# A change to a kernel

A Trainium2 kernel in raw Bass. Each change is traced through the code before it is run; then its result is given, and at the end why.

## The inputs

From the reference program:

~~~python
D_MODEL = 1024
BATCH = 1
SEQ = 256
DEPTH = 1
GRID_W = 64
CTX_LEN = 256
N_MIXERS = 2
CONV_WIDTH = 3
GLA_HEADS = 4
GLA_DK_TOT = D_MODEL // 2
GLA_DV_TOT = D_MODEL
GLA_DK = GLA_DK_TOT // GLA_HEADS
GLA_DV = GLA_DV_TOT // GLA_HEADS
GLA_GATE_RANK = 16
GLA_TAU = 16.0
GLA_CHUNK = 64
D_FF = -(-8 * D_MODEL // (3 * 256)) * 256
N_ADA = 6
EPS = 1e-6
DEPTH_2 = 2
D_FF_2 = 2816
N_NORMS = 6
HEAD_DIM = 64
CONV_CH = 512
CONV_K = 31
SWA_HQ = 8
SWA_HKV = 2
SWA_G = SWA_HQ // SWA_HKV
WINDOW = 128
BLK = 128
FOX_H = 16
AB_IN = 2 * CONV_CH + SWA_HQ * HEAD_DIM + 2 * SWA_HKV * HEAD_DIM
AB_OUT = CONV_CH + SWA_HQ * HEAD_DIM
FOX_IN = 3 * FOX_H * HEAD_DIM + FOX_H
FOX_OUT = FOX_H * HEAD_DIM
NEG = -1e30
_drawn_inputs = setup_inputs
def setup_inputs(seed=0):
    out = dict(first_inputs(seed))
    for name, value in second_inputs(seed + 1).items():
        if name != "x":
            out[name + "_2"] = value
    return out
def setup_inputs(seed=0):
    import zlib
    import numpy as np
    out = dict(_drawn_inputs(seed))
    spreads = {}
    factors = {'norm1_g': 3.016, 'norm2_g': 6.493, 'conv_ln_b_2': 2.976}
    for name, (base, spread) in spreads.items():
        noise = np.random.default_rng([zlib.crc32(name.encode()), seed]).standard_normal(out[name].shape)
        drawn = base * np.exp(spread * noise) if base else spread * noise
        out[name] = __import__('jax').numpy.asarray(drawn.astype(out[name].dtype))
    for name, factor in factors.items():
        out[name] = (out[name] * factor).astype(out[name].dtype)
    return out
~~~

## The kernel

This version passes the check below. Parts that the changes do not touch are left out, as marked.

~~~python
from contextlib import ExitStack
import concourse.bass as bass
from concourse import mybir
ALU = mybir.AluOpType
ACT = mybir.ActivationFunctionType
F32 = mybir.dt.float32
F32R = mybir.dt.float32r
AX_X = mybir.AxisListType.X
P = 128
SEQ = 256
TOKT = SEQ // P
D = 1024
KT = D // P
# ... lines 14 to 19 left out
FCH = 256
# ... lines 21 to 25 left out
CONV_K = 31
CCT = CONV_CH // P
DH = 64
SWA_HQ = 8
SWA_HKV = 2
FOX_H = 16
# ... lines 32 to 38 stand in the diff
for _s in range(8):
    BASE[_s] = _n
# ... lines 41 to 53 stand in the diff
C_CONVW, C_CB, C_LNG, C_LNB, C_PRE = 0, 24, 28, 32, 36
C_G1 = C_PRE + 4 * 8
# ... lines 56 to 64 left out
TAPM = 8
# ... lines 66 to 72 left out
def x_count(b, t, h):
    return 4 * b + 2 * t + h + 1
# ... lines 75 to 78 left out
FINAL_EVENT = 2
# ... lines 80 to 89 left out
def block_program(nc, out, **w):
# ... lines 91 to 112 left out
    with ExitStack() as ctx:
        def sb(name, shape, dt=F32):
            return ctx.enter_context(nc.sbuf_tensor(name, shape, dt))
        def sem(name):
            return ctx.enter_context(nc.semaphore(name))
        ps = ctx.enter_context(nc.psum_tensor("ps", [P, 8, 512], F32))
# ... lines 119 to 123 left out
        xn = sb("xn", [P, TOKT, D])
        xT_pair = sb("xT_pair", [P, 2, KT, SEQ], F32R)
        xT_hi, xT_lo = xT_pair[:, 0, :, :], xT_pair[:, 1, :, :]
        yT_hi = sb("yT_hi", [P, KT, SEQ], F32R)
        yT_lo = sb("yT_lo", [P, KT, SEQ], F32R)
        act_pair = sb("act_pair", [P, 2 * TOKT, FCH])
        sil = act_pair[:, 0:TOKT, :]
        hid = act_pair[:, TOKT:2 * TOKT, :]
# ... lines 132 to 145 left out
        stat = sb("stat", [P, 3, 32])
# ... lines 147 to 152 left out
        def part(at, *shape):
# ... lines 154 to 203 left out
        zf_hi, zf_lo = [v[:, 4:8, :].rearrange("p k c -> p (k c)").rearrange("p (k c) -> p k c", k=KT) for v in (yT_hi, yT_lo)]
        zf_4 = part(7168, 4, SEQ)
        pT_fox = part(10240, 2, 2, 384)
        v_fox = tmp
        p_fox = xn[:, :, :].rearrange("p t d -> p (t d)")[:, 0:1536].rearrange(
            "p (b h s) -> p b h s", b=2, h=2)
# ... lines 210 to 216 stand in the diff
        e_sum = tmp[:, :, :].rearrange("p t d -> p (t d)").rearrange("p (e k c) -> p e k c", e=4, k=4)
        eT_hi, eT_lo = [v[:, :, :].rearrange("p k c -> p (k c)").rearrange("p (e k c) -> p e k c", e=4, k=4) for v in (yT_hi, yT_lo)]
# ... lines 219 to 224 left out
        raw_done = sem("raw_done")
        w_used = sem("w_used")
# ... lines 227 to 280 left out
        x_new = sem("x_new")
        xn_done = sem("xn_done")
        xT_ps = sem("xT_ps")
        xT_hi_ok = sem("xT_hi_ok")
        xT_ok = sem("xT_ok")
# ... lines 286 to 299 stand in the diff
        hT_hi_ok = sem("hT_hi_ok")
        hT_ok = sem("hT_ok")
# ... lines 302 to 318 left out
        yT_hi_ok = sem("yT_hi_ok")
# ... lines 320 to 358 left out
        def source(n):
# ... lines 360 to 372 stand in the diff
            return NCH * SEVEN.index(s) + i
        def sums_count(s):
            return 2 + SEVEN.index(s) + (s > AB)
# ... lines 376 to 401 left out
        block = ctx.enter_context(nc.Block())
        @block.sync
        def _(sp):
# ... lines 405 to 410 left out
            def columns(n, wd, k0, c0, width, kts=4):
                dst = raw[:, raw_slot(n), 0:kts * width].rearrange("p (k c) -> p k c", k=kts)
                h = kts // 2
                return [(dst[:, i:i + h, :], wd[:, k0 + i:k0 + i + h, c0:c0 + width]) for i in (0, h)]
            def pair_rows(n, wd, k):
                dst = raw[:, raw_slot(n), :].rearrange("p (k c) -> p k c", k=2)
                return [(dst[:, i:i + 1, :], wd[:, bass.ds(k + i, 1), :]) for i in range(2)]
            def up_unit(n, gate, up, k0, c0):
                dst = raw[:, raw_slot(n), :].rearrange("p (k h c) -> p k h c", k=4, h=2)
# ... lines 420 to 429 left out
            def load_seven(s):
                gate, up, down = ffn_weights(s)
                n = BASE[s]
                def chunk(o, c):
                    for h in range(2):
                        load(n + o + h, 0, up_unit(n + o + h, gate, up, 4 * h, c * FCH))
                def half_chunk(o, c, h):
                    load(n + o, 0, up_unit(n + o, gate, up, 4 * h, c * FCH))
                def down_rows(o, c):
                    load(n + o, 0, pair_rows(n + o, down, 2 * c))
                def block(i, p):
                    dst = (b_11, b_12, b_22, b_21)[i].rearrange("p (k c) -> p k c", k=4)
# ... lines 442 to 487 stand in the diff
                    if q == 3 and a == 1:
                        sp.wait_ge(xT_ps, 4)
                    for s in range(2):
                        sp.dma_start(quarter_raw[q][a][:, :, s, :], ada_1[:, 4 * a:4 * a + 4, s, q * QUARTER:(q + 1) * QUARTER])                            .then_inc(quarter_landed[q][a], 16)
            def load_mod(q):
                if q >= 4:
                    sp.wait_ge(mod_sum_ps, q - 3)
# ... lines 495 to 501 left out
            def load_conv(i):
                section, k0, half = conv_units[i]
# ... lines 504 to 506 left out
            def load_part(i, a):
                section, k0, half = conv_units[i]
                dst, src = columns(n + i, conv_in, k0, section * D + half * 512, 512)[a]
# ... lines 510 to 598 left out
        def _(pe):
# ... lines 600 to 689 left out
            def row_first(n, banks):
                row_part(n, 0, 0, banks)
                row_part(n, 0, 1, banks).then_inc(w_used, 1)
            def row_second(n, banks):
                row_part(n, 1, 0, banks).then_inc(up_tok0, 1)
                row_part(n, 1, 1, banks).then_inc(w_used, 1)
            def turn_rows(bank):
                for f in range(2):
                    for t in range(TOKT):
                        tr = pe.transpose(ps[:, bank, f * SEQ + t * P:f * SEQ + (t + 1) * P], hid[:, t, tok(f)], ident[:, :])
                tr.then_inc(hT_ps, 1)
            def turn_pair(bank, half):
                for f in range(2):
                    for t in range(TOKT):
                        tr = pe.transpose(ps[:, bank, f * SEQ + t * P:f * SEQ + (t + 1) * P], (u_2, s_5)[t][:, half * FCH + f * P:half * FCH + (f + 1) * P],
                                          ident[:, :])
                tr.then_inc(hT_ps, 1)
            def seven_part(n, a_hi, a_lo, bank, first):
# ... lines 708 to 718 left out
            def block_of(h, t):
                return [v[:, 4 * h:4 * h + 4, tok(t)] for v in (xT_hi, xT_lo)]
            def sum_of(e):
                return [v[:, e, :, :] for v in (eT_hi, eT_lo)]
            def seven(s):
                f, n = ffn_index(s), BASE[s]
                g = SEVEN.index(s)
                def down(o, i):
# ... lines 727 to 737 left out
                    for t in range(TOKT):
                        products(t, hT_hi, hi, i == 0)
                        pe.wait_ge(raw_done, n + o + 1)
                        products(t, hT_hi, lo, False)
# ... lines 742 to 763 stand in the diff
                    pe.wait_ge(gate2_done, KT)
                    pe.matmul(ps[:, bank, :], ones[:, :], gate2_acc[:, h * 512:(h + 1) * 512], start=True, stop=True).then_inc(ada_ps, 1)
                first_units(s, (0, 1))
                second_unit(s, 1)
                row_first(n + 2, (2, 3))
                pe.wait_ge(hid_done, 2 * row_count(s, 0) + 2)
# ... lines 770 to 825 stand in the diff
                    pe.wait_ge(ada_row_a, 3)
                turn_rows(1)
                down_part(last - 1, yT_hi, yT_lo, 2, 0, False, False, ks=(1,))
                pe.wait_ge(hT_ok, NCH * (f + 1))
                down_part(last, yT_hi, yT_lo, 0, 0, False, True).then_inc(y_tok0, 1)
                down_part(last - 1, yT_hi, yT_lo, 2, 1, False, False).then_inc(w_used, 1)
# ... lines 832 to 1199 left out
        def _(act):
# ... lines 1201 to 1261 left out
            def between(b, func=None):
# ... lines 1263 to 1290 left out
                elif s in UNSCALED:
# ... lines 1292 to 1304 left out
                    else:
# ... lines 1306 to 1315 left out
                        act.activation(stat[:, 1, c:c + 2], stat[:, 2, c:c + 2], ACT.Sqrt).then_inc(x_std, 2)
# ... lines 1317 to 1321 left out
            def quad_hi(n):
                p, q = QUAD_OF[n]
# ... lines 1324 to 1337 stand in the diff
                f, n = ffn_index(s), BASE[s]
                def gates(last, banks):
                    for t in range(TOKT):
# ... lines 1341 to 1347 stand in the diff
                        if t == 0:
                            act.wait_ge(up_tok0, row_count(s, c) + 1)
                        else:
                            act.wait_ge(w_used, n + o + 1)
                        act.activation(sil[:, t, :], ps[:, banks[t], 0:FCH], ACT.Silu, scale=factor(t)).then_inc(sil_done, 1)
                def turned(i, bank, dst=hT_hi[:, :, :]):
                    act.wait_ge(hT_ps, turn_count(s, i) + 1)
                    act.activation(dst, ps[:, bank, :].rearrange("p (f c) -> p f c", f=2), ACT.Copy).then_inc(hT_hi_ok, 1)
                def hi(*os):
                    for o in os:
                        if n + o in QUAD_OF:
# ... lines 1359 to 1374 stand in the diff
                    for h in range(first, last):
                        a = act.activation(alibi[:, h, :], alibi[:, SWA_HQ - 1, :], ACT.Copy, scale=-2.0 ** (-8.0 * (h + 1) / SWA_HQ))
                    if last == SWA_HQ:
                        a.then_inc(bias_built, 1)
                def factor(t):
                    return 1.0 if s == FFN0 else token_factor(s, t)
                def gate_row(h, bank):
                    if s != FFN0:
                        return
                    act.wait_ge(ada_ps, 4 + h)
                    act.activation(gate2_row[:, h * 512:(h + 1) * 512], ps[:, bank, :], ACT.Copy).then_inc(ada_row_a, 1)
                if s == FFN0:
                    act.wait_ge(gain_ok, 1)
# ... lines 1388 to 1461 stand in the diff
            act.dma_start(par_rows[C_B1:C_B1 + 16, 0, :], w["ada_b"][:, 0:2 * D].rearrange("l (r q) -> (l r) q", q=P)).then_inc(par_landed, 16)
            act.wait_ge(consts, 1)
            warm_up(ACT.Silu)
            act.wait_ge(c_ps, 1)
            act.activation(cond[:, :], ps[:, 5, 0:KT], ACT.Silu).then_inc(cond_ready, 1)
# ... lines 1467 to 1665 left out
            def distances(i):
                act.wait_ge(d_ps, i + 1)
                for g in range(2):
                    h = 2 * i + g
                    src = ps[:, g, 0:SEQ]
                    act.activation(decay[:, h, 0:P], src[:, 0:P], ACT.Identity, bias=zf[:, 6, h:h + 1])
                    a = act.activation(decay[:, h, P:3 * P], src, ACT.Identity, bias=zf[:, 6, 16 + h:17 + h])
                a.then_inc(d_raw_a, 1)
# ... lines 1674 to 1716 left out
        def _(dve):
# ... lines 1718 to 1768 left out
            def residual(b, t):
# ... lines 1770 to 1774 left out
                if b <= FFN0:
                    dve.wait_ge(w_used if t else y_tok0, weight_count(y_unit(b)) if t else b + 1)
                    dve.tensor_tensor(tmp[:, t, :], output(t), gate2_row if b else rows[:, 1, :], ALU.mult).then_inc(t_done, 1)
                    scale = 1.0
                else:
# ... lines 1780 to 1782 left out
                    scale = 1.0 if b in (AB, FOX) else 0.5
                dve.wait_ge(t_done, 2 * b + t + 1 - sum(q < (b, t) for q in QUICK))
                for h in range(2):
                    c = slice(h * 512, (h + 1) * 512)
                    o = dve.scalar_tensor_tensor(x[:, t, c], tmp[:, t, c], scale, x[:, t, c], ALU.mult, ALU.add)
                    o.then_inc(x_mid if b == FFN0 else x_new, 1)
            def joined_roots():
# ... lines 1790 to 1792 left out
                link(dve.tensor_scalar(stat[:, 1, c:c + 2], stat[:, 0, f:f + 2], EPS, EPS * EPS, ALU.mult, ALU.add))
                dve.tensor_tensor(stat[:, 2, c:c + 2], stat[:, 1, c:c + 2], stat[:, 0, c:c + 2], ALU.add).then_inc(both_sq, 1)
                dve.wait_ge(x_std, f + 2)
                dve.reciprocal(stat[:, 2, f:f + 2], stat[:, 1, f:f + 2]).then_inc(x_rstd, 2)
                dve.wait_ge(x_std, c + 2)
                dve.reciprocal(stat[:, 2, c:c + 2], stat[:, 1, c:c + 2]).then_inc(x_rstd, 2)
            def final_x(t):
                f = 2 * FINAL_EVENT + t
                for h in range(2):
                    c = slice(h * 512, (h + 1) * 512)
                    dve.tensor_scalar(x[:, t, c], xn[:, t, c], stat[:, 2, f:f + 1], None, ALU.mult).then_inc(x_new, 1)
            def norm_x(s, t):
                r = rms_x(x_event(s), t)
                dve.scalar_tensor_tensor(xn[:, t, :], x[:, t, :], r, rows[:, 0, :], ALU.mult, ALU.mult).then_inc(xn_done, 1)
            def turned_lo(s, t, halves=(0, 1)):
                for h in halves:
                    dve.wait_ge(xT_hi_ok, 4 * s + 2 * t + h + 1)
                    if s == FFN0:
# ... lines 1811 to 1863 left out
            def seven(s):
                f, n = ffn_index(s), BASE[s]
                g = SEVEN.index(s)
                def hidden(last, banks):
# ... lines 1868 to 1873 stand in the diff
                        dve.tensor_tensor(hid[:, t, :], ps[:, banks[t], FCH:2 * FCH], sil[:, t, :], ALU.mult).then_inc(hid_done, 1)
                def turned(i, bank, dst=hT_lo[:, :, :], hi=hT_hi[:, :, :]):
                    dve.wait_ge(hT_hi_ok, NCH * f + 1 + i)
                    dve.tensor_tensor(dst, ps[:, bank, :].rearrange("p (f c) -> p f c", f=2), hi.bitcast(F32),
                                      ALU.subtract).then_inc(hT_ok, 1)
# ... lines 1879 to 1888 stand in the diff
                    dve.scalar_tensor_tensor(e_sum[:, 1, :, :], e_sum[:, 0, :, :], -1.0, a_11, ALU.mult, ALU.subtract).then_inc(e_ok, 1)
                    dve.wait_ge(e_ok, 5 * g + 4)
                    dve.scalar_tensor_tensor(e_sum[:, 3, :, :], e_sum[:, 1, :, :], -1.0, a_12, ALU.mult, ALU.subtract).then_inc(e_ok, 1)
                def x_sums_lo():
# ... lines 1893 to 1930 stand in the diff
                    for k in ks:
# ... lines 1932 to 1936 left out
                        dve.scalar_tensor_tensor(gate2_acc, gate2_slot[k % 3], cond[:, k:k + 1], gate2_acc,
                                                 ALU.mult, ALU.add).then_inc(gate2_done, 1)
                c = 2 * x_event(s)
# ... lines 1940 to 2024 stand in the diff
            for t in range(TOKT):
                dve.tensor_scalar(xn[:, t, :], x[:, t, :], rms_x(0, t), None, ALU.mult).then_inc(xn_done, 1)
            def modulation(q):
                dve.wait_ge(mod_ps, q + 1)
                c = slice(2 * q, 2 * q + 2)
# ... lines 2030 to 2320 left out
        def _(pool):
# ... lines 2322 to 2345 left out
            for j in range(TAPJ):
                k0, k1 = TAPM * j, min(TAPM * (j + 1), CONV_K)
# ... lines 2348 to 2368 left out
            def shift2_section():
                link(pool.memset(ada_acc, 0.0))
                pool.dma_start(ada_acc[0:1, :], w["ada_b"][:, SHIFT2 * D:(SHIFT2 + 1) * D]).then_inc(ada_p_bias, 16)
# ... lines 2372 to 2388 stand in the diff
            load_ada_p(0)
# ... lines 2390 to 2457 left out
~~~

## The check

Each version is built for the chip and then run in the instruction-level simulator with its race detector on. The run must end, and the outputs must be finite and agree with the reference within bounds. A version can fail by a data race, a semaphore race, a deadlock, NaN or inf, wrong values, a read of memory that it has not written, or a refusal by the build. The simulator fills memory that was never written with NaN and refuses most reads of bytes that still belong to an earlier tile. The race detector takes semaphore waits and drains, with what follows from them, as order. Queue order serves between TensorE's matmuls and transposes, except in the row-tile case below; on another engine it does not order a compute instruction's write after an earlier compute instruction's read, whatever the distance. It also counts as data races, when nothing orders them, two engines on one PSUM bank and 32-partition quadrant, reads included; two matmuls from different row tiles of one tiling mode into one bank and quadrant; and two Pool instructions in which different Q7 cores both read or both write the same 16 partitions, the cores being counted from each operand's start partition. A wait on an engine's compute instruction covers its earlier compute instructions. Most reads of SBUF or PSUM bytes last written under another tensor's name are refused, padding included.

## Change 1, to the kernel above

~~~diff
--- before.py
+++ after.py
@@ -32,7 +32,7 @@
 GRID_W = 64
 CONV, FFN0, FFN1, AB, FFN2, FFN3, FOX, FFN4 = range(8)
 SEVEN = (FFN0, FFN1, FFN2, FFN3, FFN4)
-SEVEN_UNITS = 42
+SEVEN_UNITS = 45
 UNITS = {CONV: 16, AB: 11, FOX: 16, **{s: SEVEN_UNITS for s in SEVEN}}
 BASE = {}
 _n = 0
@@ -41,13 +41,17 @@
     _n += UNITS[_s]
 TOTAL = _n
 Q_B21, Q_B11, Q_T1, Q_T2, Q_T3, Q_B22, Q_T4 = range(7)
-QUAD_AT = ({8: Q_B21, 9: Q_B11, 10: Q_T1, 11: Q_T2, 13: Q_T3, 14: Q_B22, 15: Q_T4},
-           {19: Q_B21, 21: Q_B11, 22: Q_T1, 23: Q_T2, 25: Q_T3, 26: Q_B22, 27: Q_T4},
-           {28: Q_B21, 29: Q_B11, 31: Q_T1, 32: Q_T2, 34: Q_T3, 35: Q_B22, 36: Q_T4})
+QUAD_AT = ({5: Q_B11, 6: Q_B21, 8: Q_T1, 9: Q_T2, 10: Q_B22, 11: Q_T3, 12: Q_T4},
+           {13: Q_B11, 14: Q_B21, 16: Q_T1, 17: Q_T2, 19: Q_T3, 20: Q_B22, 21: Q_T4},
+           {22: Q_B11, 23: Q_B21, 25: Q_T1, 26: Q_T2, 28: Q_T3, 29: Q_B22, 30: Q_T4},
+           {31: Q_B11, 32: Q_B21, 34: Q_T1, 35: Q_T2, 37: Q_T3, 38: Q_B22, 39: Q_T4})
+QUADS = len(QUAD_AT)
+UNIT_OF = [{q: o for o, q in at.items()} for at in QUAD_AT]
 LAST_QUAD = max(QUAD_AT[-1])
-QUAD_CHUNK = (3, 6, 8)
-ROW_CHUNKS = (0, 1, 2, 5, 10)
-VECTOR_SUMS = ((0, Q_T1), (0, Q_T2), (1, Q_T1), (1, Q_T2), (1, Q_T4), (2, Q_T1), (2, Q_T2))
+QUAD_CHUNK = (2, 4, 6, 8)
+QUAD_BANKS = ((0, 1, 3, 2), (2, 3, 0, 1), (1, 0, 2, 3), (3, 2, 1, 0))
+ROW_CHUNKS = (0, 1, 10)
+VECTOR_SUMS = tuple((p, q) for p in range(QUADS) for q in (Q_T1, Q_T2))
 QUAD_OF = {BASE[s] + o: (p, q) for s in SEVEN for p, at in enumerate(QUAD_AT) for o, q in at.items()}
 RING = [n for n in range(TOTAL) if n not in QUAD_OF]
 RING_POS = {n: i for i, n in enumerate(RING)}
@@ -210,7 +214,7 @@
         b_11, b_12, b_22 = part(3072, SLOT), part(5120, SLOT), part(7168, SLOT)
         b_21 = rows_flat[:, 2048:4096]
         t_1, t_2 = [b[:, :, :].rearrange("p t d -> p (t d)") for b in (tmp, xn)]
-        quad_src = {Q_B21: b_21, Q_B11: b_11, Q_T1: t_1, Q_T2: t_2, Q_T3: b_12, Q_B22: b_22}
+        quad_src = {Q_B21: b_21, Q_B11: b_11, Q_T1: t_1, Q_T2: t_2, Q_T3: b_12, Q_B22: b_22, Q_T4: b_21}
         s_1, u_2 = part(9216, 512), part(9728, 512)
         s_5, u_3 = rows[:, 0, 0:512], rows[:, 0, 512:1024]
         x_sum = xn[:, :, :].rearrange("p t d -> p (t d)").rearrange("p (k c) -> p k c", k=KT)
@@ -286,14 +290,16 @@
         rows_landed = sem("rows_landed")
         out_landed = sem("out_landed")
         up_tok0 = sem("up_tok0")
-        quad_landed = [sem(f"quad_landed{i}") for i in range(3)]
+        quad_landed = [sem(f"quad_landed{i}") for i in range(4)]
         e_ok = sem("e_ok")
         t3_landed = sem("t3_landed")
         t4_landed = sem("t4_landed")
         sum_ok = sem("sum_ok")
         quad_out = sem("quad_out")
         c_ok = sem("c_ok")
+        c_second = sem("c_second")
         quad_hid = sem("quad_hid")
+        quad_hid_first = sem("quad_hid_first")
         sil_done = sem("sil_done")
         hid_done = sem("hid_done")
         hT_ps = sem("hT_ps")
@@ -360,13 +366,15 @@
             if n not in QUAD_OF:
                 return raw[:, raw_slot(n), :]
             p, q = QUAD_OF[n]
-            return quad_src[q] if q != Q_T4 else (t_2 if p == 1 else b_21)
+            return quad_src[q]
         def pair_no(s, p):
-            return 3 * SEVEN.index(s) + p
+            return QUADS * SEVEN.index(s) + p
+        def c_count(s, p, k):
+            return 2 * pair_no(s, p) + SEVEN.index(s) + (2 * (p > 0) - (p > 0) if False else (p > 0)) + k + 1
         def sum_count(s, p, q):
             return len(VECTOR_SUMS) * SEVEN.index(s) + VECTOR_SUMS.index((p, q)) + 1
         def t3_count(s, p):
-            return 16 * (3 * SEVEN.index(s) + p + 1)
+            return 16 * (pair_no(s, p) + 1)
         def row_count(s, c):
             return len(ROW_CHUNKS) * SEVEN.index(s) + ROW_CHUNKS.index(c)
         def turn_count(s, i):
@@ -442,46 +450,47 @@
                     wd, k0 = ((gate, 0), (up, 0), (up, 4), (gate, 4))[i]
                     c0 = QUAD_CHUNK[p] * FCH
                     for h in (0, 2):
-                        sp.dma_start(dst[:, h:h + 2, :], wd[:, k0 + h:k0 + h + 2, c0:c0 + 512]).then_inc(quad_landed[max(i - 1, 0)], 16)
+                        sp.dma_start(dst[:, h:h + 2, :], wd[:, k0 + h:k0 + h + 2, c0:c0 + 512]).then_inc(quad_landed[i], 16)
+                def next_block(i, p):
+                    u = UNIT_OF[p - 1]
+                    if i == 0:
+                        sp.wait_ge(sum_ok, sum_count(s, p - 1, Q_T1))
+                    for q in ((Q_B11,), (Q_T3,), (Q_B22, Q_T3), (Q_T4,))[i]:
+                        sp.wait_ge(raw_done, n + u[q] + 1)
+                    block(i, p)
                 chunk(0, 0)
                 chunk(2, 1)
                 down_rows(4, 0)
-                chunk(5, 2)
-                down_rows(7, 1)
                 sp.wait_ge(x_new, x_count(s - 1, 1, 1))
                 block(0, 0)
                 block(1, 0)
+                down_rows(7, 1)
                 block(3, 0)
                 block(2, 0)
-                down_rows(12, 2)
-                chunk(16, 5)
-                sp.wait_ge(raw_done, n + 10)
-                block(0, 1)
+                down_rows(15, 2)
                 down_rows(18, 3)
-                sp.wait_ge(raw_done, n + 14)
-                block(1, 1)
-                sp.wait_ge(raw_done, n + 15)
-                block(2, 1)
-                sp.wait_ge(raw_done, n + 16)
-                block(3, 1)
-                down_rows(20, 4)
-                down_rows(24, 5)
-                down_rows(30, 6)
-                down_rows(33, 7)
-                sp.wait_ge(raw_done, n + 22)
-                block(0, 2)
-                half_chunk(37, 10, 0)
-                sp.wait_ge(sum_ok, sum_count(s, 1, Q_T4))
-                block(3, 2)
-                sp.wait_ge(raw_done, n + 26)
-                block(1, 2)
-                sp.wait_ge(raw_done, n + 27)
-                block(2, 2)
-                half_chunk(38, 10, 1)
-                down_rows(39, 8)
+                next_block(0, 1)
+                down_rows(24, 4)
+                next_block(1, 1)
+                next_block(2, 1)
+                next_block(3, 1)
+                next_block(0, 2)
+                down_rows(27, 5)
+                down_rows(33, 6)
+                next_block(1, 2)
+                next_block(2, 2)
+                next_block(3, 2)
+                next_block(0, 3)
+                down_rows(36, 7)
+                half_chunk(40, 10, 0)
+                next_block(1, 3)
+                next_block(2, 3)
+                next_block(3, 3)
+                half_chunk(41, 10, 1)
                 load_rows(s)
-                down_rows(40, 9)
-                down_rows(41, 10)
+                down_rows(42, 8)
+                down_rows(43, 9)
+                down_rows(44, 10)
             ada_1 = ada_w[:, :, 0:2 * D].rearrange("p k (s c) -> p k s c", s=2)
             def load_quarter(q):
                 for a in range(2):
@@ -742,22 +751,31 @@
                         pe.wait_ge(hT_ok, NCH * f + i + 1)
                         mm = products(t, hT_lo, hi, False)
                     mm.then_inc(w_used, 1)
-                def pair(p, at, a, b, c, fill):
-                    i = pair_no(s, p)
-                    seven_part(n + at[0], *block_of(1, 0), b, True)
-                    fill(0)
-                    seven_part(n + at[1], *block_of(0, 0), a, True)
-                    fill(1)
+                def pair(p, fill):
+                    i, u = pair_no(s, p), UNIT_OF[p]
+                    a, b, c, t = QUAD_BANKS[p]
+                    seven_part(n + u[Q_B11], *block_of(0, 0), a, True)
+                    fill(0, t)
+                    seven_part(n + u[Q_B21], *block_of(1, 0), b, True)
+                    fill(1, t)
                     pe.wait_ge(yT_ok, sums_count(s) + 1)
-                    seven_part(n + at[2], *sum_of(0), c, True)
+                    seven_part(n + u[Q_T1], *sum_of(0), c, True)
                     pe.wait_ge(quad_out, 6 * i + 1)
-                    seven_part(n + at[3], *sum_of(1), a, False)
-                    fill(2)
-                    pe.wait_ge(quad_out, 6 * i + 4)
-                    seven_part(n + at[4], *sum_of(2), a, False)
-                    seven_part(n + at[5], *sum_of(3), c, False)
-                    pe.wait_ge(quad_out, 6 * i + 5)
-                    seven_part(n + at[6], *block_of(1, 1), a, False)
+                    seven_part(n + u[Q_T2], *sum_of(1), a, False)
+                    if p == 0:
+                        pe.wait_ge(quad_out, 6 * i + 2)
+                        seven_part(n + u[Q_B22], *sum_of(3), c, False)
+                        pe.wait_ge(quad_out, 6 * i + 4)
+                        seven_part(n + u[Q_T3], *sum_of(2), a, False)
+                        pe.wait_ge(c_ok, c_count(s, p, 0))
+                        seven_part(n + u[Q_T4], *block_of(1, 1), b, True)
+                    else:
+                        fill(2, t)
+                        pe.wait_ge(quad_out, 6 * i + 4)
+                        seven_part(n + u[Q_T3], *sum_of(2), a, False)
+                        seven_part(n + u[Q_B22], *sum_of(3), c, False)
+                        pe.wait_ge(quad_out, 6 * i + 5)
+                        seven_part(n + u[Q_T4], *block_of(1, 1), a, False)
                 def gate_row(h, bank):
                     if s != FFN0:
                         return
@@ -770,56 +788,40 @@
                 turn_rows(4)
                 row_second(n + 3, (2, 3))
                 down(4, 0)
-                row_first(n + 5, (0, 1))
-                pe.wait_ge(hid_done, 2 * row_count(s, 1) + 2)
-                turn_rows(2)
-                row_second(n + 6, (0, 1))
-                down(7, 1)
-                def fill_first(i):
+                def fill_first(i, bank):
+                    if i == 0:
+                        pe.wait_ge(hid_done, 2 * row_count(s, 1) + 2)
+                        turn_rows(bank)
                     if i == 1:
-                        pe.wait_ge(hid_done, 2 * row_count(s, 2) + 2)
-                        turn_rows(0)
-                    if i == 2:
-                        down(12, 2)
-                pair(0, (8, 9, 10, 11, 13, 14, 15), 2, 3, 1, fill_first)
-                pe.wait_ge(c_ok, 3 * pair_no(s, 0) + 1)
-                row_first(n + 16, (3, 0))
-                pe.wait_ge(quad_hid, 2 * pair_no(s, 0) + 2)
+                        down(7, 1)
+                pair(0, fill_first)
+                def fill(p):
+                    def part(i, bank):
+                        c, u = QUAD_CHUNK[p - 1], UNIT_OF[p]
+                        if i == 0:
+                            pe.wait_ge(quad_hid, pair_no(s, p - 1) + 1)
+                            pe.wait_ge(quad_hid_first, pair_no(s, p - 1) + 1)
+                            turn_pair(QUAD_BANKS[p - 1][1], 0)
+                        if i == 1:
+                            down(u[Q_B21] + 1, c)
+                            turn_pair(QUAD_BANKS[p - 1][1], 1)
+                        if i == 2:
+                            down(u[Q_T2] + 1, c + 1)
+                    return part
+                for p in range(1, QUADS):
+                    pair(p, fill(p))
+                row_first(n + 40, (0, 2))
+                pe.wait_ge(quad_hid, pair_no(s, 3) + 1)
+                pe.wait_ge(quad_hid_first, pair_no(s, 3) + 1)
                 turn_pair(1, 0)
-                row_second(n + 17, (3, 0))
-                down(18, 3)
-                turn_pair(2, 1)
-                def fill_second(i):
-                    if i == 0:
-                        down(20, 4)
-                        pe.wait_ge(hid_done, 2 * row_count(s, 5) + 2)
-                    if i == 1:
-                        turn_rows(2)
-                    if i == 2:
-                        down(24, 5)
-                pair(1, (19, 21, 22, 23, 25, 26, 27), 3, 1, 0, fill_second)
-                def fill_third(i):
-                    if i == 0:
-                        pe.wait_ge(quad_hid, 2 * pair_no(s, 1) + 2)
-                        turn_pair(1, 0)
-                    if i == 1:
-                        down(30, 6)
-                        turn_pair(3, 1)
-                    if i == 2:
-                        down(33, 7)
-                pair(2, (28, 29, 31, 32, 34, 35, 36), 0, 2, 1, fill_third)
-                pe.wait_ge(c_ok, 3 * pair_no(s, 2) + 1)
-                row_first(n + 37, (2, 3))
-                pe.wait_ge(quad_hid, 2 * pair_no(s, 2) + 2)
-                turn_pair(1, 0)
-                row_part(n + 38, 1, 0, (2, 3)).then_inc(up_tok0, 1)
-                row_part(n + 38, 1, 1, (2, 3)).then_inc(w_used, 1)
-                turn_pair(0, 1)
-                down(39, 8)
+                row_part(n + 41, 1, 0, (0, 2)).then_inc(up_tok0, 1)
+                row_part(n + 41, 1, 1, (0, 2)).then_inc(w_used, 1)
+                turn_pair(3, 1)
+                down(42, 8)
                 gate_row(0, 1)
                 last = n + SEVEN_UNITS - 1
                 pe.wait_ge(hT_ok, NCH * (f + 1) - 1)
-                gate_row(1, 0)
+                gate_row(1, 3)
                 down_part(last - 1, yT_hi, yT_lo, 2, 0, False, False, ks=(0,))
                 pe.wait_ge(hid_done, 2 * row_count(s, 10) + 2)
                 if s == FFN0:
@@ -1324,14 +1326,14 @@
                 s = max(k for k in SEVEN if BASE[k] <= n)
                 i = pair_no(s, p)
                 if q in (Q_B11, Q_B22, Q_B21):
-                    act.wait_ge(quad_landed[{Q_B11: 0, Q_B22: 1, Q_B21: 2}[q]], (64 if q == Q_B11 else 32) * (i + 1))
+                    act.wait_ge(quad_landed[{Q_B11: 0, Q_B22: 2, Q_B21: 3}[q]], 32 * (i + 1))
                 else:
                     if (p, q) in VECTOR_SUMS:
                         act.wait_ge(sum_ok, sum_count(s, p, q))
                     elif q == Q_T3:
                         act.wait_ge(t3_landed, t3_count(s, p))
                     else:
-                        act.wait_ge(t4_landed, 16 * (2 * SEVEN.index(s) + p // 2 + 1))
+                        act.wait_ge(t4_landed, t3_count(s, p))
                 act.wait_ge(w_used, n - NSLOT + 1)
                 act.activation(w_hi[:, slot_of(n), :], source(n), ACT.Copy).then_inc(hi_ready, 1)
             def seven(s):
@@ -1341,7 +1343,7 @@
                         if t == 0:
                             act.wait_ge(up_tok0, row_count(s, 10 if last else 0) + 1)
                         else:
-                            act.wait_ge(w_used, n + (39 if last else 2))
+                            act.wait_ge(w_used, n + (42 if last else 2))
                         act.activation(sil[:, t, :], ps[:, banks[t], 0:FCH], ACT.Silu, scale=factor(t)).then_inc(sil_done, 1)
                 def row_gates(c, o, banks):
                     for t in range(TOKT):
@@ -1359,16 +1361,24 @@
                             quad_hi(n + o)
                         else:
                             split(n + o)
-                def copy(o, bank, dst):
+                def copy(o, bank, dst, scale=1.0):
                     act.wait_ge(w_used, n + o + 1)
-                    act.activation(dst, ps[:, bank, :], ACT.Copy).then_inc(quad_out, 1)
+                    act.activation(dst, ps[:, bank, :], ACT.Copy, scale=scale).then_inc(quad_out, 1)
+                def copies(p, q):
+                    a, b, c, t = QUAD_BANKS[p]
+                    copy(UNIT_OF[p][q], *{Q_B11: (a, s_1), Q_T1: (c, s_5), Q_T2: (a, u_2), Q_T3: (a, u_3)}[q],
+                         1.0 if q == Q_B11 else -1.0)
                 def silu_first(p):
-                    act.wait_ge(c_ok, 3 * pair_no(s, p) + 1)
+                    act.wait_ge(c_ok, c_count(s, p, 0))
                     act.activation(s_1, s_1, ACT.Silu, scale=factor(0)).then_inc(quad_out, 1)
-                def silu_second(p, o, bank):
-                    act.wait_ge(c_ok, 3 * pair_no(s, p) + 2)
-                    act.wait_ge(w_used, n + o + 1)
-                    act.activation(u_3, ps[:, bank, :], ACT.Silu, scale=factor(1)).then_inc(quad_out, 1)
+                def silu_second(p):
+                    act.wait_ge(c_second, pair_no(s, p) + 1)
+                    if p == 0:
+                        act.wait_ge(c_ok, c_count(s, p, 2))
+                        act.activation(u_3, u_3, ACT.Silu, scale=factor(1)).then_inc(quad_out, 1)
+                        return
+                    act.wait_ge(w_used, n + UNIT_OF[p][Q_T4] + 1)
+                    act.activation(u_3, ps[:, QUAD_BANKS[p][0], :], ACT.Silu, scale=factor(1)).then_inc(quad_out, 1)
                 def distances(first, last):
                     if first == 0:
                         act.wait_ge(dist_built, 1)
@@ -1388,74 +1398,58 @@
                 else:
                     act.wait_ge(x_rstd, 2 * x_event(s) + 2)
                 gates(0, (0, 1))
-                hi(3, 4)
+                hi(3)
+                act.wait_ge(e_ok, 5 * SEVEN.index(s) + 5)
+                act.activation(eT_hi, e_sum, ACT.Copy).then_inc(yT_hi_ok, 1)
+                hi(4)
                 turned(0, 4)
                 hi(5)
                 row_gates(1, 3, (2, 3))
                 hi(6)
-                act.wait_ge(e_ok, 5 * SEVEN.index(s) + 5)
-                act.activation(eT_hi, e_sum, ACT.Copy).then_inc(yT_hi_ok, 1)
-                hi(7)
+                copies(0, Q_B11)
                 turned(1, 2)
-                hi(8)
-                row_gates(2, 6, (0, 1))
-                hi(9, 10, 11)
-                copy(9, 2, s_1)
-                turned(2, 0)
+                hi(7, 8, 9)
+                silu_first(0)
+                hi(10)
+                copies(0, Q_T1)
+                hi(11)
+                copies(0, Q_T2)
                 hi(12)
-                copy(10, 1, s_5)
                 hi(13)
-                silu_first(0)
-                copy(11, 2, u_2)
-                hi(14, 15)
-                copy(13, 2, u_3)
-                hi(16, 17)
-                silu_second(0, 15, 2)
-                hi(18, 19)
-                turned(3, 1)
-                row_gates(5, 17, (3, 0))
-                hi(20, 21)
-                if s == FFN1:
-                    distances(0, SWA_HQ // 2)
-                turned(4, 2)
-                hi(22, 23)
-                if s == FFN1:
-                    distances(SWA_HQ // 2, SWA_HQ)
-                copy(21, 3, s_1)
-                turned(5, 2)
-                hi(24)
-                copy(22, 0, s_5)
-                hi(25)
-                silu_first(1)
-                copy(23, 3, u_2)
-                hi(26, 27)
-                copy(25, 3, u_3)
-                hi(28, 29)
-                silu_second(1, 27, 3)
-                hi(30)
-                turned(6, 1)
-                hi(31)
-                copy(29, 0, s_1)
-                hi(32, 33)
-                turned(7, 3)
-                copy(31, 1, s_5)
-                hi(34)
-                silu_first(2)
-                copy(32, 0, u_2)
-                hi(35, 36)
-                copy(34, 0, u_3)
-                hi(37, 38)
-                silu_second(2, 36, 0)
-                hi(39)
+                copies(0, Q_T3)
+                hi(14)
+                silu_second(0)
+                for p in range(1, QUADS):
+                    u, turn, chunk = UNIT_OF[p], QUAD_BANKS[p - 1][1], QUAD_CHUNK[p - 1]
+                    hi(u[Q_B21] + 1)
+                    turned(chunk, turn)
+                    copies(p, Q_B11)
+                    hi(u[Q_T1])
+                    if s == FFN1 and p == 1:
+                        distances(0, SWA_HQ // 2)
+                    hi(u[Q_T2])
+                    turned(chunk + 1, turn)
+                    hi(u[Q_T2] + 1)
+                    if s == FFN1 and p == 1:
+                        distances(SWA_HQ // 2, SWA_HQ)
+                    copies(p, Q_T1)
+                    silu_first(p)
+                    hi(u[Q_T3])
+                    copies(p, Q_T2)
+                    hi(u[Q_B22], u[Q_T4])
+                    copies(p, Q_T3)
+                    hi(u[Q_T4] + 1, u[Q_T4] + 2)
+                    silu_second(p)
+                hi(42)
                 turned(8, 1)
-                hi(40)
-                gates(1, (2, 3))
-                turned(9, 0, yT_hi[:, 2:4, :])
+                hi(43)
+                gates(1, (0, 2))
+                turned(9, 3, yT_hi[:, 2:4, :])
                 gate_row(0, 1)
-                hi(41)
+                hi(44)
                 warm_up(ACT.Sqrt)
                 turned(10, 1, yT_hi[:, 0:2, :])
-                gate_row(1, 0)
+                gate_row(1, 3)
                 split(n + SEVEN_UNITS)
             act.dma_start(cond_rows[:, :], w["c"].rearrange("b (r q) -> (b r) q", q=P)).then_inc(c_landed, 16)
             act.dma_start(par_rows[C_G1:C_G1 + 8, 0, :], w["norm1_g"].rearrange("l (r q) -> (l r) q", q=P)).then_inc(par_landed, 16)
@@ -1868,6 +1862,9 @@
                     for t in range(TOKT):
                         dve.wait_ge(sil_done, 2 * row_count(s, 10 if last else 0) + t + 1)
                         dve.tensor_tensor(hid[:, t, :], ps[:, banks[t], FCH:2 * FCH], sil[:, t, :], ALU.mult).then_inc(hid_done, 1)
+                def hidden_first(t):
+                    dve.wait_ge(sil_done, 2 * row_count(s, 0) + t + 1)
+                    dve.tensor_tensor(hid[:, t, :], ps[:, t, FCH:2 * FCH], sil[:, t, :], ALU.mult).then_inc(hid_done, 1)
                 def row_hidden(c, banks):
                     for t in range(TOKT):
                         dve.wait_ge(sil_done, 2 * row_count(s, c) + t + 1)
@@ -1879,10 +1876,11 @@
                 def lo(*os):
                     for o in os:
                         split(n + o)
+                a_11, a_21, a_12, a_22 = [x_sum[:, 4 * h:4 * h + 4, t * P:(t + 1) * P] for h in range(2) for t in range(TOKT)]
+                def x_whole():
+                    dve.tensor_tensor(x_sum, xT_hi.bitcast(F32), xT_lo.bitcast(F32), ALU.add).then_inc(e_ok, 1)
                 def x_sums():
-                    dve.tensor_tensor(x_sum, xT_hi.bitcast(F32), xT_lo.bitcast(F32), ALU.add).then_inc(e_ok, 1)
                     dve.wait_ge(e_ok, 5 * g + 1)
-                    a_11, a_21, a_12, a_22 = [x_sum[:, 4 * h:4 * h + 4, t * P:(t + 1) * P] for h in range(2) for t in range(TOKT)]
                     dve.tensor_tensor(e_sum[:, 0, :, :], a_22, a_21, ALU.subtract).then_inc(e_ok, 1)
                     dve.tensor_tensor(e_sum[:, 2, :, :], a_11, a_21, ALU.subtract).then_inc(e_ok, 1)
                     dve.wait_ge(e_ok, 5 * g + 2)
@@ -1893,38 +1891,38 @@
                     dve.wait_ge(yT_hi_ok, sums_count(s) + 1)
                     dve.tensor_tensor(eT_lo, e_sum, eT_hi.bitcast(F32), ALU.subtract).then_inc(yT_ok, 1)
                 def sum_first(p):
-                    dve.wait_ge(quad_landed[0], 64 * (pair_no(s, p) + 1))
+                    for i in (0, 1):
+                        dve.wait_ge(quad_landed[i], 32 * (pair_no(s, p) + 1))
                     if p:
-                        dve.wait_ge(raw_done, n + (12, 24)[p - 1])
+                        dve.wait_ge(raw_done, n + UNIT_OF[p - 1][Q_T1] + 1)
                     else:
                         dve.wait_ge(yT_ok, sums_count(s) + 1)
                     dve.tensor_tensor(t_1, b_11, b_12, ALU.add).then_inc(sum_ok, 1)
                 def sum_second(p):
-                    dve.wait_ge(quad_landed[1], 32 * (pair_no(s, p) + 1))
+                    dve.wait_ge(quad_landed[2], 32 * (pair_no(s, p) + 1))
                     dve.wait_ge(sum_ok, sum_count(s, p, Q_T1))
                     if p:
-                        dve.wait_ge(raw_done, n + (16, 28)[p - 1])
+                        dve.wait_ge(raw_done, n + UNIT_OF[p - 1][Q_T2] + 1)
+                        dve.wait_ge(t4_landed, t3_count(s, p - 1))
                     else:
                         dve.wait_ge(e_ok, 5 * g + 5)
                     dve.tensor_tensor(t_2, t_1, b_22, ALU.add).then_inc(sum_ok, 1)
-                def sum_fourth(p):
-                    dve.wait_ge(quad_landed[2], 32 * (pair_no(s, p) + 1))
-                    dve.wait_ge(raw_done, n + (12, 24)[p])
-                    dve.tensor_tensor(t_2, t_2, b_21, ALU.add).then_inc(sum_ok, 1)
-                def c_11(p, bank):
+                def c_11(p):
                     dve.wait_ge(quad_out, 6 * pair_no(s, p) + 1)
-                    dve.tensor_tensor(s_1, ps[:, bank, :], s_1, ALU.add).then_inc(c_ok, 1)
-                def c_22(p):
-                    dve.wait_ge(quad_out, 6 * pair_no(s, p) + 5)
-                    dve.tensor_tensor(s_5, s_5, u_3, ALU.add).then_inc(c_ok, 1)
-                def c_12(p, o, bank):
-                    dve.wait_ge(w_used, n + o + 1)
-                    dve.tensor_tensor(u_2, ps[:, bank, :], u_2, ALU.add).then_inc(c_ok, 1)
-                def pair_hidden(p, t):
-                    dve.wait_ge(quad_out, 6 * pair_no(s, p) + (6 if t else 3))
-                    dve.wait_ge(c_ok, 3 * pair_no(s, p) + (2 if t else 3))
-                    h, v = ((u_2, s_1), (s_5, u_3))[t]
-                    dve.scalar_tensor_tensor(h, h, -1.0, v, ALU.mult, ALU.mult).then_inc(quad_hid, 1)
+                    dve.wait_ge(w_used, n + UNIT_OF[p][Q_B21] + 1)
+                    dve.tensor_tensor(s_1, ps[:, QUAD_BANKS[p][1], :], s_1, ALU.add).then_inc(c_ok, 1)
+                def c_12(p):
+                    dve.wait_ge(quad_out, 6 * pair_no(s, p) + 4)
+                    dve.wait_ge(w_used, n + UNIT_OF[p][Q_B22] + 1)
+                    dve.scalar_tensor_tensor(u_2, ps[:, QUAD_BANKS[p][2], :], -1.0, u_2, ALU.mult, ALU.add).then_inc(c_ok, 1)
+                def c_21():
+                    dve.wait_ge(c_second, pair_no(s, 0) + 1)
+                    dve.wait_ge(w_used, n + UNIT_OF[0][Q_T4] + 1)
+                    dve.scalar_tensor_tensor(u_3, u_3, -1.0, ps[:, QUAD_BANKS[0][1], :], ALU.mult, ALU.add).then_inc(c_ok, 1)
+                def pair_hidden(p):
+                    dve.wait_ge(quad_out, 6 * pair_no(s, p) + 6)
+                    dve.wait_ge(c_second, pair_no(s, p) + 1)
+                    dve.tensor_tensor(s_5, s_5, u_3, ALU.mult).then_inc(quad_hid, 1)
                 def gate2_add(*ks):
                     if s != FFN0:
                         return
@@ -1940,85 +1938,62 @@
                 if s != FFN0:
                     dve.scalar_tensor_tensor(stat[:, 0, EPS_Y:EPS_Y + 2], stat[:, 1, c:c + 2], EPS, stat[:, 1, c:c + 2],
                                              ALU.mult, ALU.mult).then_inc(eps_y_ok, 1)
-                hidden(0, (0, 1))
+                hidden_first(0)
+                if s != FFN1:
+                    x_whole()
+                hidden_first(1)
+                if s != FFN1:
+                    x_sums()
                 lo(3, 4)
                 turned(0, 4)
                 if s == FFN1:
                     for t in range(TOKT):
                         final_x(t)
                     dve.wait_ge(x_new, x_count(FFN0, 1, 1))
+                    x_whole()
+                    x_sums()
+                x_sums_lo()
                 lo(5)
-                x_sums()
+                sum_first(0)
                 row_hidden(1, (2, 3))
                 lo(6)
-                x_sums_lo()
                 lo(7)
+                sum_second(0)
                 turned(1, 2)
-                sum_first(0)
-                lo(8)
-                sum_second(0)
-                row_hidden(2, (0, 1))
-                lo(9, 10, 11)
-                turned(2, 0)
-                lo(12)
-                c_11(0, 3)
-                lo(13, 14, 15)
-                c_22(0)
-                lo(16)
-                c_12(0, 14, 1)
-                pair_hidden(0, 0)
-                pair_hidden(0, 1)
-                lo(17)
+                c_11(0)
+                lo(8, 9, 10, 11)
+                c_12(0)
+                lo(12, 13)
                 sum_first(1)
-                gate2_add(0, 1)
-                turned(3, 1)
-                lo(18, 19)
-                sum_second(1)
-                row_hidden(5, (3, 0))
-                lo(20)
-                gate2_add(2)
-                turned(4, 2)
-                lo(21, 22)
-                gate2_add(3, 4)
-                lo(23)
-                turned(5, 2)
-                lo(24)
-                sum_fourth(1)
-                c_11(1, 1)
-                lo(25)
-                gate2_add(5)
-                lo(26, 27)
-                c_22(1)
-                lo(28)
-                c_12(1, 26, 0)
-                pair_hidden(1, 0)
-                pair_hidden(1, 1)
-                lo(29)
-                turned(6, 1)
-                lo(30)
-                sum_first(2)
-                sum_second(2)
-                lo(31, 32)
-                turned(7, 3)
-                lo(33)
-                c_11(2, 2)
-                lo(34, 35, 36)
-                c_22(2)
-                lo(37)
-                c_12(2, 35, 1)
-                pair_hidden(2, 0)
-                pair_hidden(2, 1)
-                lo(38)
+                c_21()
+                pair_hidden(0)
+                lo(14)
+                for p in range(1, QUADS):
+                    u, turn, chunk = UNIT_OF[p], QUAD_BANKS[p - 1][1], QUAD_CHUNK[p - 1]
+                    turned(chunk, turn)
+                    lo(u[Q_B21] + 1)
+                    sum_second(p)
+                    c_11(p)
+                    lo(u[Q_T1])
+                    turned(chunk + 1, turn)
+                    gate2_add(*((), (0, 1), (2, 3, 4), (5,))[p])
+                    lo(u[Q_T2], u[Q_T2] + 1, u[Q_T3], u[Q_B22])
+                    c_12(p)
+                    lo(u[Q_T4], u[Q_T4] + 1)
+                    if p < QUADS - 1:
+                        sum_first(p + 1)
+                    pair_hidden(p)
+                    lo(u[Q_T4] + 2)
+                turned(8, 1)
                 gate2_add(6, 7)
-                turned(8, 1)
-                lo(39)
+                lo(42)
                 if s == FFN3:
-                    dve.wait_ge(w_used, n + 36)
+                    dve.wait_ge(w_used, n + 39)
                     gate_weights()
-                lo(40)
-                hidden(1, (2, 3))
-                turned(9, 0, yT_lo[:, 2:4, :], yT_hi[:, 2:4, :])
-                lo(41)
+                lo(43)
+                hidden(1, (0, 2))
+                turned(9, 3, yT_lo[:, 2:4, :], yT_hi[:, 2:4, :])
+                lo(44)
                 turned(10, 1, yT_lo[:, 0:2, :], yT_hi[:, 0:2, :])
                 split(n + SEVEN_UNITS)
             n = BASE[CONV]
@@ -2372,17 +2347,21 @@
                 pool.wait_ge(ada_p_bias, 16)
             def add_blocks(s):
                 n = BASE[s]
-                for p in range(3):
+                for p in range(QUADS):
+                    i, u = pair_no(s, p), UNIT_OF[p]
                     pool.wait_ge(sum_ok, sum_count(s, p, Q_T1))
-                    pool.wait_ge(quad_landed[1], 32 * (pair_no(s, p) + 1))
+                    pool.wait_ge(quad_landed[2], 32 * (i + 1))
                     pool.dma_start(b_12, b_22, accum_op=ALU.add).then_inc(t3_landed, 16)
-                    if s == FFN0 and p:
-                        for k in ((3, 4, 5, 6), (7,))[p - 1]:
+                    if s == FFN0 and p > 1:
+                        for k in ((3, 4, 5), (6, 7))[p - 2]:
                             load_gate2(k)
-                    if p != 1:
-                        pool.wait_ge(sum_ok, sum_count(s, p, Q_T2))
-                        pool.wait_ge(raw_done, n + (9, 20, 29)[p])
-                        pool.dma_start(b_21, t_2, accum_op=ALU.add).then_inc(t4_landed, 16)
+                    pool.wait_ge(sum_ok, sum_count(s, p, Q_T2))
+                    pool.wait_ge(raw_done, n + u[Q_B21] + 1)
+                    pool.dma_start(b_21, t_2, accum_op=ALU.add).then_inc(t4_landed, 16)
+                    pool.wait_ge(quad_out, 6 * i + 5)
+                    pool.tensor_tensor(s_5, s_5, u_3, ALU.add).then_inc(c_second, 1)
+                    pool.wait_ge(c_ok, c_count(s, p, 1))
+                    pool.tensor_tensor(u_2, u_2, s_1, ALU.mult).then_inc(quad_hid_first, 1)
             pool.wait_ge(mod_ps, 2)
             shift2_section()
             pool.wait_ge(mod_ps, 4)
~~~

### Trace

1. Hunks in order, no judgement.
 - Constants: `SEVEN_UNITS` 42 to 45; four quads; `QUAD_AT`, `UNIT_OF`, `QUAD_BANKS`, `ROW_CHUNKS`, `VECTOR_SUMS`.
 - `quad_src`: `Q_T4` always lives in `b_21`.
 - Semaphores: `quad_landed` gets a fourth entry; `c_second` and `quad_hid_first` are new.
 - Helpers: `pair_no`, `c_count`, `t3_count`.
 - Sync queue: load order, `next_block`, one landed semaphore per block.
 - PE: `pair`, fills, PSUM banks from `QUAD_BANKS`, tail banks (0, 2), 1 and 3.
 - ACT: `quad_hi` waits, `copies` with scale -1, `silu_first`, `silu_second`, new order.
 - DVE: `hidden_first`, `x_whole`, `c_11`, `c_12`, `c_21`, `pair_hidden`, new order.
 - Pool: T4 accumulation for each pair, `s_5 + u_3`, `u_2 * s_1`.

2. Unit numbering. Chunks take units 0-3, down rows 4, 7, 15, 18, 24, 27, 33, 36, 42, 43, 44, half chunks 40 and 41, quads 5, 6, 8-14, 16, 17, 19-23, 25, 26, 28-32, 34, 35, 37-39. Listed for the first quad: 5, 6, 8, 9, 10, 11, 12 (seven); second: 13, 14, 16, 17, 19, 20, 21; third: 22, 23, 25, 26, 28, 29, 30; fourth: 31, 32, 34, 35, 37, 38, 39. With 11 down rows, 4 chunk halves and 2 late halves that gives 28 + 17 = 45, each unit once. The numbering closes.

3. Is `c_count` odd but right? Per FFN, `c_ok` gets three increments at p = 0 (`c_11`, `c_12`, `c_21`) and two at each of p = 1, 2, 3, so 9. The formula is 2(4g + p) + g + (p > 0) + k + 1 = 9g + 2p + (p > 0) + k + 1. For g = 0: p = 0 gives 1, 2, 3; p = 1 gives 4, 5; p = 3 gives 8, 9. For g = 1, p = 0 it gives 10. The dead conditional expression changes nothing, and every value matches.

4. Landed counts. Each block is two DMAs of 16 on its own semaphore, hence 32 per pair; `quad_hi` maps B11 to 0, B22 to 2, B21 to 3, in agreement with `block(i, p)` and its destinations `(b_11, b_12, b_22, b_21)`. The Trainium skill's DMA page warns that two DMAs in flight on one semaphore can fill an intermediate count. Only full multiples of 32 are awaited, and a later block waits for a consumer of the earlier one, so this closes.

5. `quad_out`, the counter that PE leans on. The ACT order for p = 0 is:
 `copies(0, Q_B11)` gives 1; `silu_first(0)` gives 2; `hi(10)`; `copies(0, Q_T1)` gives 3; `hi(11)`; `copies(0, Q_T2)` gives 4; `copies(0, Q_T3)` gives 5; `silu_second(0)` gives 6.
 For p > 0 the order is B11 1, T1 2, `silu_first` 3, T2 4, T3 5, `silu_second` 6. The second and third places are swapped between the two cases.

6. Does each PE wait in `pair` name the right event? `QUAD_BANKS[0]` is a = 0, b = 1, c = 3, t = 2.
 - B11 (unit 5) writes bank 0; T2 (unit 9) adds to bank 0 after `quad_out >= 6*i + 1`, the copy of bank 0 to `s_1`. Closed.
 - T1 (unit 8) writes bank 3. `copies(0, Q_T1)` reads bank 3 into `s_5` after `w_used >= n + 9`.
 - B22 (unit 10) is then added into bank 3: `pe.wait_ge(quad_out, 6 * i + 2)` and `seven_part(n + u[Q_B22], *sum_of(3), c, False)`.
 The value 6i + 2 is `silu_first(0)`, which works on `s_1` in SBUF. The read of bank 3 is 6i + 3. For p > 0 the B22 product follows a wait for 6i + 4, which covers the T1 copy.

7. Does another wait order B22 after that copy? For unit 10 PE needs its high part, made by `hi(10)`, which stands on ACT before `copies(0, Q_T1)`. Its low part comes from DVE's `lo(8, 9, 10, 11)`, reached after `c_11(0)`, which needs `quad_out` 6i + 1 and `w_used` of unit 6. Neither contains the copy. `sum_of(3)` needs `yT_ok`, set earlier by `x_sums_lo`. The body of `seven_part` is left out, but it serves all units and receives neither p nor q, so the printed call carries no copy count. Could `w_used` help? It is raised by PE itself. Slot reuse only makes ACT wait for PE, never the reverse here.

8. By hand, FFN0 (i = 0): PE finishes T1 and T2; ACT finishes `silu_first`, `quad_out` = 2, then `hi(10)`. PE passes its wait and writes bank 3 in all four quadrants. ACT, directly after `hi(10)`, is free to read bank 3 for `s_5`. DVE's split of unit 10 may take longer than the start of that copy, but products with the high part can begin before the low part exists, and no semaphore separates them in any case. The Trainium skill's PSUM page states that a TensorE write and a ScalarE read on one bank and quadrant at once collide. The copy would also pick up T1 + B22 instead of T1.

9. T3 into bank 0 waits for 6i + 4, the T2 copy: right. T4 into bank 1 with a start flag waits for `c_count(s, 0, 0)`, the `c_11` read of bank 1: right. `turn_rows` at fill 0 uses bank 2, free after `hid_done` of row chunk 1: right.

10. DVE and Pool after that. `c_12(0)` waits for `quad_out` 6i + 4 and `w_used` of unit 10. Pool's `s_5 + u_3` waits for 6i + 5; its `u_2 * s_1` waits for `c_count(s, p, 1)`, and `silu_first` is covered by the earlier 6i + 5. `pair_hidden` waits for 6i + 6 and `c_second`. These close. Pool has SBUF operands only, which is legal.

11. Could a hang come first? `sum_first(1)` stands before `c_21` on DVE and needs blocks 0 and 1 of pair 1, whose loads need `raw_done` of units 6 and 12 at most and `down_rows(24, 4)` in the ring. `lo(12, 13)` waits for the high part of 13, whose block 0 load follows `raw_done` of unit 5. ACT reaches `hi(13)` before `silu_second(0)`. The ring depth is among the lines left out, so nothing on the page shows a cycle.

12. Forecast: the counts in `c_count`, the landed semaphores and the Pool stage hold. The wait before B22 at p = 0 is one short, since it names the SiLU on `s_1` and not the T1 copy. PE's write to bank 3 and ACT's read of bank 3 are then unordered at every FFN, first at FFN0. The detector counts that as a data race, ahead of any wrong values.

Verdict before the run: it fails with a data race (chance of passing: 4 in 100).

### Result

The version failed with a data race.

~~~text
PsumBankConflict: PSUM bank conflict (core 0): Activation READ(ps) and the earlier PE WRITE(ps) both use PSUM bank 3, partitions 0-31, and nothing orders them: the earlier instruction is PE instruction #1034 and engine Activation is only synchronized with PE instructions through #1015.
Prior Instruction I-1954 :  PE Matmult out=[dt.float32@ps_set+1536:[[4096, 128], [1, 512]]] in=[dt.float32r@w_hi_set+5632:[[6144, 128], [1, 512]], dt.float32r@yT_hi_set+1920:[[2048, 128], [1, 128]]] start_tensor_calc=False stop_tensor_calc=False tile_size=(128, 128) tile_position=(0, 0) 
Current Instruction I-8374 : ACT Activation wait:S[w_used]>=25 out=[dt.float32@rows_set:[[4096, 128], [1, 512]]] in=[dt.float32@ps_set+1536:[[4096, 128], [1, 512]], 0, -1, 0] func=ActivationFunctionType.Copy  update:S[quad_out]++1
~~~

## Trying a fix

Steps 6 to 8 found this fault: the message's bank 3 read with `w_used` 25 is FFN0's T1 copy (16 + 8 + 1), against PE's B22 product. The wait must name count `6 * i + 3`. Separately, FFN1 holds a printed deadlock: ACT waits for `e_ok` before `turned(0, 4)`, while DVE's `turned(0, 4)` precedes `x_sums()`.

~~~diff
--- before.py
+++ after.py
@@ -764,5 +764,5 @@
                     seven_part(n + u[Q_T2], *sum_of(1), a, False)
                     if p == 0:
-                        pe.wait_ge(quad_out, 6 * i + 2)
+                        pe.wait_ge(quad_out, 6 * i + 3)
                         seven_part(n + u[Q_B22], *sum_of(3), c, False)
                         pe.wait_ge(quad_out, 6 * i + 4)
@@ -1399,9 +1399,14 @@
                     act.wait_ge(x_rstd, 2 * x_event(s) + 2)
                 gates(0, (0, 1))
+                def x_sums_hi():
+                    act.wait_ge(e_ok, 5 * SEVEN.index(s) + 5)
+                    act.activation(eT_hi, e_sum, ACT.Copy).then_inc(yT_hi_ok, 1)
                 hi(3)
-                act.wait_ge(e_ok, 5 * SEVEN.index(s) + 5)
-                act.activation(eT_hi, e_sum, ACT.Copy).then_inc(yT_hi_ok, 1)
+                if s != FFN1:
+                    x_sums_hi()
                 hi(4)
                 turned(0, 4)
+                if s == FFN1:
+                    x_sums_hi()
                 hi(5)
                 row_gates(1, 3, (2, 3))
~~~

Count 3 completes the bank 3 copy before B22; neither that copy nor what ACT issues before it needs PE work after T1, so the longer wait makes no cycle. At FFN1, ACT now turns chunk 0 before waiting for the sums, matching DVE's order, and still makes `eT_hi` before `hi(5)`. No count or space changes. The remaining risks are ring depth and aliases in left-out lines, or another fault that the early stop hid in later blocks. A pass is somewhat more likely than not. Chance of passing: 66 in 100.

The patched version passed the check.

The run confirms that the two hunks together pass the check; the patched version was not run on a chip. Count `6 * i + 3` cures the race with just the order needed, giving up any start of B22 before the T1 copy ends. No run tested either hunk alone, and none shows the FFN1 deadlock, though printed waits give it. Placing B22 behind the wait for `6 * i + 4` would also serve, with more order than needed.

## Why change 1 failed

Rule, from the PSUM page and the check: two engines, here TensorE and ScalarE, must not touch one bank and quadrant unordered. Before the change, each pair's T3 and B22 products both stood behind the wait for `6 * i + 4`, the T2 copy, which ACT made after the T1 copy.

Second rule: two engines that wait for each other must not both put the wait ahead of the step that the other one waits for. At FFN1, DVE turns chunk 0 before it makes the sums. ACT had kept that order, with `turned(0, 4)` ahead of its `e_ok` wait; the change put the wait first, so each engine would wait for the other. This rests on the printed lines, not on a run.

A chip could be harmed (not run): the PSUM page reports PSUM_COLLISION and wrong data for such a pair when the two accesses overlap in time, and the copy could also take in B22 products.

The trace in hindsight. Steps 5 and 6 decided it.

Step 11 is one unit too high where it says "`raw_done` of units 6 and 12 at most". `next_block(0, 1)` waits for n + 6 and `next_block(1, 1)` for n + 12, which are units 5 and 11.

Its closing words, "nothing on the page shows a cycle", are false. It followed the loads and pair 0, but not the branch `if s == FFN1:` on DVE, where `turned(0, 4)` comes before `x_sums()`.

Step 7 judged the left-out body of `seven_part` from its arguments; the message's "nothing orders them" settles that doubt. Step 11 left the ring depth open. The failing run stopped at the conflict, so it says nothing of a later hang, while the patched version, whose printed lines keep these unit numbers, ended.

To carry over. When several kinds of instruction on one engine raise one counter and their order differs between the first trip and the rest, list the events by value for each trip and check that, before a PSUM bank is written again, some wait covers the last read of that bank. When a wait moves, compare both engines' order again in each branch that treats one block apart.
